# A change to a kernel

A Trainium2 kernel in raw Bass. Each change is traced through the code before it is run; then its result is given, and at the end why.

## The inputs

From the reference program:

~~~python
D_MODEL = 1024
BATCH = 1
SEQ = 1024
DEPTH = 1
MIX_WIDTH = 512
N_BRANCH = 4
MLA_HEADS = 8
QK_NOPE = 64
QK_ROPE = 32
V_HEAD = 64
Q_LORA = 384
KV_LORA = 256
ROPE_THETA = 10000.0
Q_BLOCK = 128
POOL_WINDOWS = (2, 4, 8, 16)
POOL_GROUP = MIX_WIDTH // 4
SSD_HEADS = 8
SSD_HEADDIM = 64
SSD_GROUPS = 2
SSD_STATE = 64
SSD_CHUNK = 128
CONV_WIDTH = 4
SSD_XBC = SSD_HEADS * SSD_HEADDIM + 2 * SSD_GROUPS * SSD_STATE
LRU_BLOCKS = 8
LRU_BLOCK = MIX_WIDTH // LRU_BLOCKS
LRU_C = 8.0
D_FF = 4 * D_MODEL
PLE_DIM = 256
EPS = 1e-6
SPLIT_SIZES = (Q_LORA, KV_LORA, QK_ROPE,
               MIX_WIDTH,
               MIX_WIDTH, SSD_XBC, SSD_HEADS,
               MIX_WIDTH, MIX_WIDTH,
               N_BRANCH * D_MODEL)
IN_COLS = sum(SPLIT_SIZES)
GRID_W = 64
CTX_LEN = 256
CHUNK = 64
GLA_HEADS = 4
GLA_DK = 64
GLA_DV = 128
GLA_GATE_RANK = 16
GLA_GATE_TAU = 16.0
RET_HEADS = 4
RET_DK = 128
RET_DV = 128
RET_GAMMA_EXP0 = 5
ROPE_BASE = 10000.0
N_EXPERTS = 16
EXPERT_FF = 1408
def setup_inputs(seed=0):
    out = dict(first_inputs(seed))
    for name, value in second_inputs(seed + 1).items():
        if name != "x":
            out[name + "_2"] = value
    return out
def setup_inputs(seed=0):
    import zlib
    import numpy as np
    out = dict(_drawn_inputs(seed))
    spreads = {}
    factors = {'q_norm': 8.0,
     'kv_norm': 8.0,
     'ssd_conv_b': 7.222,
     'lru_conv_b': 3.253,
     'lru_b_a': 64.0,
     'lru_b_i': 64.0,
     'g_ple': 7.845,
     'norm1_w_2': 4.745,
     'gla_gate_b_2': 5.283,
     'gla_norm_w_2': 8.0,
     'ret_norm_w_2': 8.0,
     'norm2_w_2': 6.914}
    for name, (base, spread) in spreads.items():
        noise = np.random.default_rng([zlib.crc32(name.encode()), seed]).standard_normal(out[name].shape)
        drawn = base * np.exp(spread * noise) if base else spread * noise
        out[name] = jnp.asarray(drawn.astype(out[name].dtype))
    for name, factor in factors.items():
        out[name] = (out[name] * factor).astype(out[name].dtype)
    return out
~~~

## The kernel

This version passes the check below. Parts that the changes do not touch are left out, as marked.

~~~python
from contextlib import ExitStack
import numpy as np
import concourse.bass as bass
from concourse import mybir
F32 = mybir.dt.float32
F32R = mybir.dt.float32r
I32 = mybir.dt.int32
U32 = mybir.dt.uint32
ALU = mybir.AluOpType
AF = mybir.ActivationFunctionType
AX = mybir.AxisListType
EPS = 1e-6
T = 1024
S = 1280
# ... lines 15 to 29 left out
class Count:
    def __init__(self):
        self.at, self.holder, self.strict = {}, {}, False
# ... lines 33 to 36 left out
    def bank(self, b, *event):
        was = self.holder.get(b, ("none",))
        self.holder[b] = event
# ... lines 40 to 43 left out
    def up(self, *event):
        self.n += self.by
        if event:
            self.count.at[event] = (self.sem, self.n)
        return self.sem, self.by
# ... lines 49 to 55 left out
    def wait_ge(self, sem, value):
        return self
    def then_inc(self, sem, by):
        return self
# ... lines 60 to 90 left out
def program(nc, I, out):
    ctx = ExitStack()
    on = Count()
# ... lines 94 to 120 left out
    bank = [ctx.enter_context(nc.psum_tensor(f"bank{i}", [128, 512], F32))[:, :] for i in range(8)]
# ... lines 122 to 128 left out
    def half(h):
        return slice(h * 512, h * 512 + 512)
# ... lines 131 to 138 left out
    res = sb("res", 8 * T)
    aq2 = sb("aq2", 2 * T)
    acq, ac2 = aq2[:, 0:T], aq2[:, T:2 * T]
# ... lines 142 to 146 left out
    XH, XL = sb("XH", 8 * T, F32R, c1), sb("XL", 8 * T, F32R, c1)
    first = on.first = sem("first").sem
    def xc(j):
        return res[:, j * T:(j + 1) * T]
# ... lines 151 to 161 left out
    N_OUT, N_FF, N_PLE, N_OUT2 = 92, 100, 132, N_IN2 + 29
    NT = len(tiles)
    w_raw = [dma_sem(f"w_raw{i}") for i in range(3)]
    w_hi, w_lo, w_used = sem("w_hi"), sem("w_lo"), sem("w_used")
    def w_load(e, n):
        if n >= NT:
            return
        src, K = tiles[n]
        if n >= 3:
            e.wait_ge(*on("w_lo", n - 3))
        e.dma_start(WR[:, n % 3 * 1024:n % 3 * 1024 + K * 128], src).then_inc(*w_raw[n % 3].up("w_raw", n))
    def w_split_hi(e, n):
# ... lines 174 to 177 left out
        if n >= 2:
            e.wait_ge(*on("w_used", n - 2))
        e.wait_ge(*on("w_raw", n))
        e.activation(hi, raw, AF.Copy).then_inc(*w_hi.up("w_hi", n))
    def w_split_lo(e, n):
# ... lines 183 to 187 left out
        e.tensor_tensor(WL[:, n % 2 * 1024:n % 2 * 1024 + m], raw, hi.bitcast(F32), ALU.subtract).then_inc(
            *w_lo.up("w_lo", n))
    def gemm_steps(e, n, x, a, b, bk, last, at_k=None):
# ... lines 191 to 202 left out
        mm.then_inc(*w_used.up("gemm", n, a))
        if last:
            on.at["w_used", n] = on.at["gemm", n, a]
    def gemm(*args):
        for _ in gemm_steps(*args):
            pass
    def rstd_pe(e, acc, n, banks, key):
        for h in range(0, n, 512):
            b, m = banks[h // 512], min(512, n - h)
            e.wait_ge(*on.bank(b, *key, "mean", h // 512))
            e.matmul(bank[b][:, 0:m], ones, acc[:, h:h + m], start=True, stop=True).then_inc(
                *pe_norm.up(*key, "sum", h // 512))
    def rstd_act(e, r, D, n, banks, key):
        if act_norm.n:
            e.wait_ge(*act_norm.now)
        e.activation(warm, cn("eps"), AF.Ln).then_inc(*act_norm.up())
        for h in range(0, n, 512):
            b, m = banks[h // 512], min(512, n - h)
            e.wait_ge(*on(*key, "sum", h // 512))
            e.activation(r[:, h:h + m], bank[b][:, 0:m], AF.Ln, scale=1.0 / D, bias=cn("eps")).then_inc(
                *act_norm.up(*key, "mean", h // 512))
        for h in range(0, n, 512):
            m = min(512, n - h)
            e.wait_ge(*on(*key, "mean", h // 512))
            e.activation(r[:, h:h + m], r[:, h:h + m], AF.Exp, scale=-0.5).then_inc(
                *act_norm.up(*key, "rstd", h // 512))
# ... lines 229 to 248 left out
    def first_pe(e):
        e.wait_ge(*on("par"))
        e.wait_ge(*on("a0.sum", 7))
        rstd_pe(e, acq, T, (0, 1), ("a0",))
    def first_act(e):
        for j in range(8):
            e.wait_ge(*on("x", j // 2))
            if j > 2:
                e.wait_ge(*on("a0.sum", j - 2))
            dst = acq if j == 0 else sq[:, j % 2 * T:j % 2 * T + T]
            e.activation(dst, xc(j), AF.Square).then_inc(*a0_act.up("a0.sq", j))
# ... lines 260 to 263 left out
        for h in range(2):
            for j in range(8):
                e.wait_ge(*on("a0.x", h, j))
                o = j * T + h * 512
                e.activation(XH[:, o:o + 512], xc(j)[:, half(h)], AF.Copy).then_inc(*a0_act.up("a0.hi", h, j))
        e.wait_ge(*on("par"))
        e.activation(cf, pr("cc", 0, 16), AF.Tanh, scale=0.5).then_inc(*a0_act.up("a0.cf"))
    def first_dve(e):
        for j in range(1, 8):
# ... lines 273 to 275 left out
            e.tensor_tensor(acq, acq, sq[:, j % 2 * T:j % 2 * T + T], ALU.add).then_inc(*a0_dve.up("a0.sum", j))
        def low(h, j):
            if j % 2 == 0:
                o = j * T + h * 512
                e.wait_ge(*on("a0.hi", h, j))
                e.tensor_tensor(XL[:, o:o + 512], xc(j)[:, half(h)], XH[:, o:o + 512].bitcast(F32),
                                ALU.subtract).then_inc(*a0_dve.up("a0.lo", h, j))
# ... lines 283 to 294 left out
    def first_pool(e):
        w_split_lo(e, 0)
        w_split_lo(e, 1)
        for h in range(2):
            for j in range(1, 8, 2):
                o = j * T + h * 512
                e.wait_ge(*on("a0.hi", h, j))
                e.tensor_tensor(XL[:, o:o + 512], xc(j)[:, half(h)], XH[:, o:o + 512].bitcast(F32),
                                ALU.subtract).then_inc(*a0_pool.up("a0.lo", h, j))
# ... lines 304 to 318 left out
    def inproj_act(e):
        for m in range(60):
            for h in range(2):
                if h == 0 or m >= 28:
                    e.wait_ge(*on("gemm", m, h * 512))
# ... lines 324 to 330 left out
    def inproj_dve(e):
        for m in range(60):
            for h in range(2):
                if h == 1 and m < 28:
                    e.wait_ge(*on("gemm", m, 512))
# ... lines 336 to 415 left out
    def attention_pe(e, st):
# ... lines 417 to 423 left out
        for s, key in enumerate(("q", "kv")):
            e.wait_ge(*on("mla.sum", s))
# ... lines 426 to 596 left out
        V = mla_dve
# ... lines 598 to 667 left out
        V = mla_dve
# ... lines 669 to 685 left out
        V = mla_dve
# ... lines 687 to 891 left out
        V = ssd_dve
# ... lines 893 to 961 left out
    def ssd_dve_(e, st):
        V = ssd_dve
# ... lines 964 to 973 left out
        e.tensor_tensor(deN, bank[7][:, 0:64], acN, ALU.subtract).then_inc(*V.up("ssd.de"))
# ... lines 975 to 1031 left out
    def ssd_pre_dve(e, h):
        V = ssd_dve
        g, i = h // 4, h % 2
        Lh, Mh = (a[:, i * T:(i + 1) * T] for a in LM[h // 2 % 2])
        for k in range(2):
# ... lines 1037 to 1039 left out
            for cc in range(4 * k, 4 * k + 4):
                e.tensor_scalar(Lh[:, cc * 128:cc * 128 + 128], bank[B_S[0][k]][:, cc % 4 * 128:cc % 4 * 128 + 128],
                                acN[:, cc * 8 + h:cc * 8 + h + 1], 0.0, ALU.subtract, ALU.min).then_inc(
# ... lines 1043 to 1132 left out
        V = lru_dve
# ... lines 1134 to 1222 left out
    def pool_dve(e, st):
        V = pl_dve
        for g in range(4):
# ... lines 1226 to 1240 left out
            e.tensor_tensor(d[:, 16:32], d[:, 16:32], rw[:, 16:32], ALU.subtract).then_inc(*V.up())
            e.scalar_tensor_tensor(d[:, 32:], cur[:, 32:], 1.0 / (2 << g), rw[:, 32:], ALU.mult, ALU.subtract).then_inc(
# ... lines 1243 to 1247 left out
    YH, YL = sb("YH", 8 * T, F32R, c2), sb("YL", 8 * T, F32R, c2)
# ... lines 1249 to 1254 left out
    br_act, br_dve, br_pool = sem("act_branch"), sem("dve_branch"), sem("pool_branch")
    ff_pe, ff_act, ff_dve, ff_pool = sem("pe_ff"), sem("act_ff"), sem("dve_ff"), sem("pool_ff")
# ... lines 1257 to 1270 left out
    rN = stg[:, T:2 * T]
# ... lines 1272 to 1282 left out
    def branch_sp(e):
# ... lines 1284 to 1287 left out
        for n in range(32):
            b, m = divmod(n, 8)
            w_load(e, 60 + n + 3)
# ... lines 1291 to 1298 left out
        for m in range(8):
            for h in range(2):
                if m:
                    e.wait_ge(*on("wo.ev", m - 1, h))
                e.dma_start(ac2[:, half(h)], I["xT"][m][:, half(h)]).then_inc(*d_xin[h].up("wo.x", m, h))
            if m < 5:
                w_load(e, N_OUT + m + 3)
# ... lines 1306 to 1310 left out
            e.wait_ge(*on("br.ylo", n - 4))
        e.dma_start(tj(yr, n % 4), D_y[n]).then_inc(*d_yin[n % 4].up("br.y", n))
    def branch_pe(e):
        for n in range(32):
            b, m = divmod(n, 8)
            off = b % 2 * 4 * T
            for h in range(2):
                bk = (2 * n + h) % 8
                e.wait_ge(*on.bank(bk, "br.ev", n, h))
                gemm(e, 60 + n, xs(T, off=off), h * 512, h * 512 + 512, bk, h == 1,
# ... lines 1321 to 1327 stand in the diff
    def branch_y_act(e, b, j):
        n = 4 * b + j
        o = (b % 2 * 4 + j) * T
        e.wait_ge(*on("br.y", n))
        if b > 1:
            e.wait_ge(*on("w_used", 60 + 8 * (b - 2) + 7))
        e.activation(XH[:, o:o + T], tj(yr, n % 4), AF.Copy).then_inc(*br_act.up("br.yhi", n))
    def branch_act(e):
        join(e, "pool")
# ... lines 1337 to 1339 left out
        for n in range(32):
            b, m = divmod(n, 8)
# ... lines 1342 to 1345 left out
        for h in range(2):
            for j in range(8):
                o = j * T + h * 512
                e.wait_ge(*on("br.acc", 24 + j, h))
                e.wait_ge(*on("w_used", 91))
                e.activation(XH[:, o:o + 512], mrg[:, o:o + 512], AF.Copy).then_inc(*br_act.up("wo.hi", h, j))
        e.wait_ge(*on("wo.lo", 1, 7))
        for m in range(8):
            if m < 6:
                w_split_hi(e, N_OUT + m + 2)
# ... lines 1356 to 1370 stand in the diff
        e.activation(YH[:, o:o + 512], xc(m)[:, half(h)], AF.Copy, scale=pr(gain, m)).then_inc(*A.up(nxt + ".hi", h, m))
    def next_lo(e, V, nxt, gain, m, h):
        o = m * T + h * 512
        e.wait_ge(*on(nxt + ".hi", h, m))
        e.scalar_tensor_tensor(YL[:, o:o + 512], xc(m)[:, half(h)], pr(gain, m), YH[:, o:o + 512].bitcast(F32),
                               ALU.mult, ALU.subtract).then_inc(*V.up(nxt + ".lo", h, m))
    def sum_sq_act(e, A, key, m, h):
        q = 2 * m + h
        e.wait_ge(*on(key + ".res", m, h))
        if m:
            if q >= 6:
                e.wait_ge(*on(key + ".q_free", q - 4))
            e.activation(q_slot(q), xc(m)[:, half(h)], AF.Square).then_inc(*A.up(key + ".sq", m, h))
        else:
            e.activation(acq[:, half(h)], xc(m)[:, half(h)], AF.Square).then_inc(*A.up(key + ".sq", m, h))
    def branch_dve(e):
        V = br_dve
        join(e, "pool")
        join(e, "inproj")
        def y_lo(b, j):
# ... lines 1391 to 1393 left out
            e.tensor_tensor(XL[:, o:o + T], tj(yr, n % 4), XH[:, o:o + T].bitcast(F32), ALU.subtract).then_inc(
# ... lines 1395 to 1397 left out
        for n in range(32):
            b, m = divmod(n, 8)
# ... lines 1400 to 1403 left out
            for h in range(2):
                bk = (2 * n + h) % 8
                dst = mrg[:, m * T + h * 512:m * T + h * 512 + 512]
                e.wait_ge(*on("gemm", 60 + n, h * 512))
                e.wait_ge(*on("br.g", n))
                e.scalar_tensor_tensor(g_[:, half(h)] if b else dst, g_[:, half(h)], 1.0, bank[bk][:, :], ALU.add,
                                       ALU.mult).then_inc(*V.up("br.ev", n, h))
# ... lines 1411 to 1414 left out
        def low(h, j):
            if j % 2 == 0:
                o = j * T + h * 512
                e.wait_ge(*on("wo.hi", h, j))
                e.tensor_tensor(XL[:, o:o + 512], mrg[:, o:o + 512], XH[:, o:o + 512].bitcast(F32),
                                ALU.subtract).then_inc(*V.up("wo.lo", h, j))
        for h in range(2):
            for j in range(8):
                low(h, j)
        for m in range(8):
# ... lines 1425 to 1446 stand in the diff
        q = 2 * m + h - lag
        if 2 <= q < 16:
            e.wait_ge(*on(key + ".sq", q // 2, q % 2))
            a = acq[:, half(q % 2)]
            e.tensor_tensor(a, a, q_slot(q), ALU.add).then_inc(*V.up(key + ".q_free", q))
            on.at[key + ".sum",] = on.at[key + ".q_free", q]
    def branch_pool(e):
        for n in range(32):
            w_split_lo(e, 62 + n)
        for h in range(2):
            for j in range(1, 8, 2):
                o = j * T + h * 512
                e.wait_ge(*on("wo.hi", h, j))
                e.tensor_tensor(XL[:, o:o + 512], mrg[:, o:o + 512], XH[:, o:o + 512].bitcast(F32),
                                ALU.subtract).then_inc(*br_pool.up("wo.lo", h, j))
        for m in range(6):
# ... lines 1463 to 1477 stand in the diff
        return -(-base[name] // 32) * 32
    def quarter(a, k):
        return a[:, k * 512:k * 512 + 512]
    YLf, XHf, XLf = (placed(f"{n}f", addr(n), 8 * T) for n in ("YL", "XH", "XL"))
    FACTOR_AT = {B11: range(4), B21: range(4, 8), T1: range(8, 12), B22: range(12, 16), T2: range(0, 8, 2),
                 T3: range(8, 16, 2), T4: range(1, 9, 2)}
    def FH(i, k):
        return quarter(XH if i in (T2, T3, T4) else YH, FACTOR_AT[i][k])
# ... lines 1486 to 1492 stand in the diff
                          placed("aqr", addr("aq2"), 2048, F32R))
    UH_ = [quarter(WH, 0), quarter(WH, 1), quarter(WRr, 0), quarter(WH, 2), quarter(WH, 3), quarter(aqr, 2)]
    UL_ = [quarter(WL, 0), quarter(WL, 1), quarter(WRr, 1), quarter(WL, 2), quarter(WL, 3), quarter(aqr, 3)]
    last_h, last_l = (quarter(XH, 15), quarter(aqr, 0)), (quarter(XL, 15), quarter(aqr, 1))
    US = [a11, a12, quarter(WRf, 1), quarter(WLf, 2), quarter(WLf, 3), s3_at, a22]
    UP_SUM = {2: (a21, a22, ALU.add), 3: (US[2], a11, ALU.subtract), 4: (a12, US[3], ALU.subtract),
              5: (a11, a21, ALU.subtract)}
    def UH(n, i):
        return last_h[n % 2] if i == 6 else UH_[i]
# ... lines 1502 to 1504 left out
    def rN_(h):
        return rN[:, half(h)]
    UP_OUT = ((0, 0), (0, 1), (1, 1), (1, 0))
    def up_slot_free(e, n, b):
        if n:
            e.wait_ge(*on("h.out", 2 * n - 2 + UP_OUT[b][0], UP_OUT[b][1]))
        else:
            e.wait_ge(*on("w_used", N_FF - 1))
    def up_load(e, n):
        for t in range(2):
            if n == 0:
                e.wait_ge(*on("w_lo", (97, 99)[t]))
            else:
                for i in (4, 5):
                    e.wait_ge(*on("up.sum", n - 1, i))
# ... lines 1520 to 1522 left out
    def up_unit_free(e, n, i):
        if i == 6:
            e.wait_ge(*(on("up.mm", n - 2, 6) if n > 1 else on("ff", "sum", 1) if n else on("w_used", N_FF - 1)))
        elif n:
            e.wait_ge(*on("up.mm", n - 1, i))
        else:
            e.wait_ge(*(on("w_used", 98), on("w_used", 98), on("w_lo", 98), on("w_used", 99), on("w_used", 99),
                        on("wo.ev", 7, 1))[i])
    def up_sum(e, n, i):
        p, q, op = UP_SUM[i]
        for t in range(2):
            e.wait_ge(*on("up.raw", n, t))
        if i == 5:
            e.wait_ge(*(on("up.lo", n - 1, 5) if n else on("w_used", N_FF - 1)))
        else:
            up_unit_free(e, n, i)
        if i in (3, 4):
            e.wait_ge(*on("up.sum", n, i - 1))
        e.tensor_tensor(US[i], p, q, op).then_inc(*ff_dve.up("up.sum", n, i))
    def up_hi(e, n, i):
        if i in UP_SUM:
            e.wait_ge(*on("up.sum", n, i))
        else:
            e.wait_ge(*on("up.raw", n, i // 6))
        if i in (0, 1, 5, 6):
            up_unit_free(e, n, i)
        e.activation(UH(n, i), US[i], AF.Copy).then_inc(*ff_act.up("up.hi", n, i))
    def up_lo(e, n, i):
        e.wait_ge(*on("up.hi", n, i))
        if i in (2, 3):
            e.wait_ge(*on("up.sum", n, i + 1))
        e.tensor_tensor(UL(n, i), US[i], UH(n, i).bitcast(F32), ALU.subtract).then_inc(*ff_pool.up("up.lo", n, i))
    def block_of(m, h):
        return ((B11, None), (B21, B22))[m // 4][h], m % 4
    def gain(m, h):
        return xc(m)[:, half(h)], pr("g_mlp", m)
    def block_hi(e, m, h):
        i, k = block_of(m, h)
        if i is None:
            factor_hi(e, T1, k)
            return
        x, g = gain(m, h)
        e.wait_ge(*on("wo.res", m, h))
        e.activation(FH(i, k), x, AF.Copy, scale=g).then_inc(*br_act.up("ff.phi", i, k))
    def block_lo(e, m, h):
        i, k = block_of(m, h)
        if i is None:
            e.wait_ge(*on("wo.res", k, 1))
            e.tensor_tensor(FS(T1, k), xc(k)[:, half(1)], xc(k)[:, half(0)], ALU.subtract).then_inc(
                *br_dve.up("ff.psum", T1, k))
            e.wait_ge(*on("ff.phi", T1, k))
            e.scalar_tensor_tensor(FL(T1, k), FS(T1, k), pr("g_mlp", k), FH(T1, k).bitcast(F32), ALU.mult,
                                   ALU.subtract).then_inc(*br_dve.up("ff.plo", T1, k))
            return
        x, g = gain(m, h)
        e.wait_ge(*on("ff.phi", i, k))
        e.scalar_tensor_tensor(FL(i, k), x, g, FH(i, k).bitcast(F32), ALU.mult, ALU.subtract).then_inc(
# ... lines 1580 to 1609 stand in the diff
        q, k = divmod(j, 8)
        if q == 0:
            e.wait_ge(*on("up.mm", 15, (0, 1, 2, 4)[k // 2]))
        elif q == 1:
            e.wait_ge(*on("up.mm", 15, 6))
            for o in UP_OUT:
                e.wait_ge(*on("h.out", 30 + o[0], o[1]))
        else:
            e.wait_ge(*on("w_used", N_FF + 8 * q - 9))
        for h in range(2):
            e.wait_ge(*on("h.out", j, h))
        e.dma_start(DS[q % 2][:, k * T:(k + 1) * T], D_f[j]).then_inc(*d_fin[k].up("h.in", j))
    def down_hi(e, j):
        q, k = divmod(j, 8)
        e.wait_ge(*on("h.in", j))
        e.activation(DH[q % 2][:, k * T:(k + 1) * T], DS[q % 2][:, k * T:(k + 1) * T], AF.Copy).then_inc(
            *ff_act.up("ff.fhi", j))
    def down_lo(e, s, j):
        q, k = divmod(j, 8)
# ... lines 1629 to 1634 stand in the diff
        t, h = UP_OUT[b]
        e.wait_ge(*on("up.sq", n, b))
        e.dma_start(D_f[2 * n + t][:, half(h)], c_slots[b]).then_inc(*d_hout[b].up("h.out", 2 * n + t, h))
    def ff_sp(e):
        up_load(e, 1)
        for n in range(15):
            if n:
                up_store(e, n - 1, 3)
            up_store(e, n, 0)
            if n < 14:
                up_load(e, n + 2)
            up_store(e, n, 1)
            up_store(e, n, 2)
        for t in (0, 2):
            for i in (4, 5):
                e.wait_ge(*on("up.sum", 15, i))
            for i in (0, 1, 6):
# ... lines 1652 to 1685 stand in the diff
                e.wait_ge(*on.bank(bk, "up.free", n, i))
                e.wait_ge(*on("up.lo", n, i))
                for k in range(4):
                    if n == 0:
                        e.wait_ge(*on("ff.plo", i, k))
                    whi, wlo = (w(n, i)[:, k * 128:k * 128 + 128] for w in (UH, UL))
                    xhi, xlo = FH(i, k), FL(i, k)
                    e.matmul(bank[bk][:, :], whi, xhi, start=k == 0, stop=False)
# ... lines 1694 to 1701 stand in the diff
                for i in range(2):
                    for h in range(2):
                        e.wait_ge(*on("ada.diag", i))
                        e.wait_ge(*on.bank(4 + 2 * i + h, "ada.ev", 47, i))
                        for k in range(4):
                            o = (4 * h + k) * 128
                            mm = e.matmul(bank[4 + 2 * i + h][:, k * 128:k * 128 + 128], ones, (ac2, acq)[i][:, o:o + 128],
                                          start=True, stop=True)
                        mm.then_inc(*ff_pe.up("ada.bc", i, h))
            for h in range(2):
                bk = (2 * t + h) % 4
                e.wait_ge(*on.bank(bk, "ff.ev", t, h))
                gemm(e, N_FF + t, xs(T, DH[q % 2], DL[q % 2]), h * 512, h * 512 + 512, bk, h == 1,
                     (lambda k: e.wait_ge(*on("ff.flo", 8 * q + k))) if m == 0 else None)
    def up_keep(e, n):
        e.wait_ge(*(on("up.ev", n - 1, 3) if n else on("w_used", N_FF - 1)))
        e.wait_ge(*on("up.mm", n, 0))
        e.activation(first_kept, bank[up_bank(n, 0)][:, :], AF.Copy).then_inc(*ff_act.up("up.free", n, 0))
    def up_square(e, n, b):
        e.wait_ge(*on("up.ev", n, b))
# ... lines 1722 to 1737 stand in the diff
                up_hi(e, n + 1, i)
            up_square(e, n, 0)
            up_hi(e, n + 1, 2)
            up_hi(e, n + 1, 3)
            up_square(e, n, 1)
            up_hi(e, n + 1, 4)
            up_square(e, n, 2)
            up_hi(e, n + 1, 5)
            up_square(e, n, 3)
        up_keep(e, 15)
        down_hi(e, 0)
# ... lines 1749 to 1768 stand in the diff
                    if t == 24 and h == 0:
                        e.wait_ge(*on("w_used", N_FF + 23))
                    next_hi(e, A, "ff", "ple", "g_ple", m, h)
# ... lines 1772 to 1782 stand in the diff
            def relu(b):
                e.wait_ge(*V.now)
                e.scalar_tensor_tensor(c_slots[b], c_slots[b], 0.0, rN_(UP_OUT[b][1]), ALU.max, ALU.mult).then_inc(
                    *V.up("up.ev", n, b))
            e.wait_ge(*on("up.mm", n, 1))
            e.wait_ge(*on("up.free", n, 0))
            e.wait_ge(*on("ff", "rstd", 1))
            up_slot_free(e, n, 0)
            e.tensor_tensor(c11, p1, first_kept, ALU.add).then_inc(*V.up("up.free", n, 1))
            relu(0)
            if n < 15:
                up_sum(e, n + 1, 2)
            else:
                down_lo(e, V, 0)
                down_lo(e, V, 1)
# ... lines 1798 to 1803 left out
            if n < 15:
                up_sum(e, n + 1, 3)
# ... lines 1806 to 1809 left out
            if n < 15:
                up_sum(e, n + 1, 4)
                up_sum(e, n + 1, 5)
            else:
                down_lo(e, V, 4)
                down_lo(e, V, 5)
# ... lines 1816 to 1829 left out
        for i in range(2):
            for k in range(8):
                e.tensor_scalar((ac2, acq)[i][:, k * 128:k * 128 + 128], ident, cf[:, 2 * k + i:2 * k + i + 1], None,
                                ALU.mult).then_inc(*V.up("ada.diag", i))
        for t in range(32):
            q, m = divmod(t, 8)
            a = list(ada_of(t))
            for h in range(2):
                for i in a[2 * h:2 * h + 2]:
                    ada_dve(e, i)
                rs = xc(m)[:, half(h)]
                e.wait_ge(*on("gemm", N_FF + t, h * 512))
                e.tensor_tensor(rs, rs, bank[(2 * t + h) % 4][:, :], ALU.add).then_inc(*V.up("ff.ev", t, h))
                if q == 3:
                    on.at["ff.res", m, h] = V.now
                    sum_sq_dve(e, V, "ff", m, h)
                    next_lo(e, V, "ple", "g_ple", m, h)
        sum_sq_dve(e, V, "ff", 8, 0)
# ... lines 1848 to 1851 left out
    def ada_dve(e, a):
        V = ff_dve
        raw = (ac2, acq)[a % 2]
        e.wait_ge(*on("ada", a))
        for i in range(2):
            to = mod[:, a, i:i + 1]
            for h in range(2):
                if a == 0:
                    e.wait_ge(*on("ada.bc", i, h))
                e.wait_ge(*V.now)
                e.tensor_tensor_reduce(quarter(stg, h), raw[:, half(h)], bank[4 + 2 * i + h][:, :], 1.0,
# ... lines 1863 to 1878 stand in the diff
        w_split_lo(e, N_FF)
        down_lo(e, ff_pool, 2)
# ... lines 1881 to 1888 stand in the diff
        e.dma_start(pT, I["pT"]).then_inc(*d_p.up("pT"))
        for t in range(len(PLE)):
            w_load(e, N_PLE + t + 3)
    def ple_bank(t, i):
        return (sum(8 if two else 2 for two, _ in PLE[:t]) + i) % 8
    def ple_pe(e):
        for t, (two, m) in enumerate(PLE):
            if two:
                gemm_p(e, t, m)
                continue
            for h in range(2):
                bk = ple_bank(t, h)
                e.wait_ge(*on.bank(bk, "ple.ev", m, h))
                gemm(e, N_PLE + t, xs(T, YH, YL), h * 512, h * 512 + 512, bk, h == 1,
                     (lambda k: e.wait_ge(*on("ple.lo", h, k))) if m == 0 else None)
                if m + h == 0:
                    norm_pe(e, NORM_PLE)
    def gemm_p(e, t, q):
        n = N_PLE + t
        e.wait_ge(*on("w_lo", n))
        e.wait_ge(*on("ple.plo", 3))
        for i in range(8):
            m, h = 4 * q + i // 2, i % 2
            bk = ple_bank(t, i)
            e.wait_ge(*on.bank(bk, "ple.pw", m, h))
            for k in range(2):
# ... lines 1915 to 1917 left out
                e.matmul(bank[bk][:, :], whi, xhi, start=k == 0, stop=False)
                e.matmul(bank[bk][:, :], whi, xlo, start=False, stop=False)
                mm = e.matmul(bank[bk][:, :], wlo, xhi, start=False, stop=k == 1)
            mm.then_inc(*w_used.up("ple.mm", m, h))
        on.at["w_used", n] = on.at["ple.mm", m, h]
    def ple_act(e):
        A = pl2_act
        rstd_act(e, rN, 1024, T, (6, 7), ("ple",))
# ... lines 1926 to 1929 left out
        def squares(m):
            for h in range(2):
                i = 2 * m + h
                e.wait_ge(*on("ple.res", m, h))
                if m:
                    if i > 2:
                        e.wait_ge(*on("ple.add", i - 1, 0))
                    e.activation(zs[:, half(0)], xc(m)[:, half(h)], AF.Square).then_inc(*A.up("ple.sq", i, 0))
                    if i > 2:
                        e.wait_ge(*on("ple.add", i - 1, 1))
                    e.activation(zs[:, half(1)], xc(m)[:, half(h)], AF.Square, scale=pr("g_final", m)).then_inc(
                        *A.up("ple.sq", i, 1))
                else:
                    e.activation(acq[:, half(h)], xc(m)[:, half(h)], AF.Square).then_inc(*A.up("ple.sq", i, 0))
                    e.activation(ac2[:, half(h)], xc(m)[:, half(h)], AF.Square, scale=pr("g_final", m)).then_inc(
                        *A.up("ple.sq", i, 1))
        for t, (two, m) in enumerate(PLE):
# ... lines 1947 to 1956 left out
            for h in range(2):
                e.wait_ge(*on("ple.ev", m, h))
# ... lines 1959 to 1962 left out
    def ple_dve(e):
        V = pl2_dve
        for h in range(4):
            e.wait_ge(*on("ple.phi", h))
            e.tensor_tensor(PL[:, half(h)], pT[:, half(h)], PH[:, half(h)].bitcast(F32), ALU.subtract).then_inc(
# ... lines 1968 to 1974 left out
        for t, (two, m) in enumerate(PLE):
            if two:
                continue
            for h in range(2):
                q = q_slot(h)
                e.wait_ge(*on("gemm", N_PLE + t, h * 512))
                e.wait_ge(*on("ple", "rstd", h))
                if m:
                    e.wait_ge(*on("ple.res", m - 1, h))
                e.tensor_tensor(q, bank[ple_bank(t, h)][:, :], rN[:, half(h)], ALU.mult).then_inc(*V.up("ple.ev", m, h))
            for h in range(2):
# ... lines 1986 to 1991 left out
                e.scalar_tensor_tensor(rs, q, 0.5, rs, ALU.mult, ALU.add).then_inc(*V.up("ple.res", m, h))
# ... lines 1993 to 2015 left out
        return sum(len(s) for s in SEG[:1 + max(1, *(order2.index(m) for m in ms))])
# ... lines 2017 to 2026 left out
    def in2_act(e):
        for n, s in IN2_UNITS:
            a, b = SEG[n][s]
            if s != 1:
                e.wait_ge(*on("gemm", N_IN2 + n, a))
# ... lines 2032 to 2038 left out
    def in2_dve(e):
        for n, s in IN2_UNITS:
            a, b = SEG[n][s]
            if s == 1:
                e.wait_ge(*on("gemm", N_IN2 + n, a))
# ... lines 2044 to 2063 left out
    def fin_sp(e, st):
# ... lines 2065 to 2071 left out
        for j in range(8):
# ... lines 2073 to 2076 left out
            e.dma_start(D_xb[j], xc(j)).then_inc(*d_xb[j % 4].up("xb_out", j))
    def fin_pe(e, st):
        e.wait_ge(*on("ple.sum"))
        rstd_pe(e, acq, T, (6, 7), ("fin",))
        for h in range(2):
            e.wait_ge(*on.bank(4 + h, "fin.msq", h))
            e.matmul(bank[4 + h][:, :], ones, ac2[:, half(h)], start=True, stop=True).then_inc(*f_pe.up("fin.sum2", h))
# ... lines 2084 to 2086 left out
        e.wait_ge(*on("cx.sum"))
# ... lines 2088 to 2092 left out
    CX_SQ = {3: (ac2[:, 0:512], 0, 512), 5: (ac2[:, 512:1024], 512, 1024), 7: (rc_[:, 0:512], 1024, 1536),
             9: (rc_[:, 512:768], 1536, 1792), 11: (stg2[:, 1024:1280], 1792, 2048)}
    def fin_act(e, st):
# ... lines 2096 to 2099 left out
        for h in range(2):
            e.wait_ge(*on("fin", "sum", h))
            e.activation(acq[:, half(h)], bank[6 + h][:, :], AF.Ln, scale=1.0 / 1024, bias=cn("eps")).then_inc(
# ... lines 2103 to 2109 left out
        for i in range(16):
# ... lines 2111 to 2115 left out
            if i in CX_SQ:
                e.wait_ge(*on("cx"))
                to, a, b = CX_SQ[i]
                e.activation(to, cx[:, a:b], AF.Square).then_inc(*A.up("cx.sq", a))
            if i in (13, 14):
                e.wait_ge(*on("fin", "mean", i - 13))
                e.activation(acq[:, half(i - 13)], acq[:, half(i - 13)], AF.Exp, scale=-0.5).then_inc(
# ... lines 2123 to 2132 left out
    def fin_dve(e, st):
        V = f_dve
# ... lines 2135 to 2143 left out
        def low(i):
            if i >= 0:
# ... lines 2146 to 2148 left out
                e.scalar_tensor_tensor(XL2[:, o:o + 512], hb_[:, i % 4 * 512:i % 4 * 512 + 512], mod[:, j, 0:1],
                                       XH2[:, o:o + 512].bitcast(F32), ALU.add, ALU.subtract).then_inc(
# ... lines 2151 to 2160 left out
        e.tensor_tensor(ac2[:, 0:512], ac2[:, 0:512], ac2[:, 512:1024], ALU.add).then_inc(*V.up())
        e.wait_ge(*V.now)
        e.tensor_tensor(ac2[:, 0:512], ac2[:, 0:512], rc_[:, 0:512], ALU.add).then_inc(*V.up())
        e.wait_ge(*V.now)
        e.tensor_tensor(rc_[:, 0:256], ac2[:, 0:256], ac2[:, 256:512], ALU.add).then_inc(*V.up())
# ... lines 2166 to 2168 left out
        e.tensor_tensor(rc_[:, 0:256], rc_[:, 0:256], stg2[:, 1024:1280], ALU.add).then_inc(*V.up("cx.sum"))
        st.upto("fin")
        st.upto("fin2")
        for j in range(8):
# ... lines 2173 to 2179 left out
            e.tensor_tensor(XL2[:, j * S + T:j * S + S], cj, XH2[:, j * S + T:j * S + S].bitcast(F32),
                            ALU.subtract).then_inc(*V.up("cx.lo", j))
        for j in range(8):
            st.upto("xb", j)
            e.scalar_tensor_tensor(xc(j), xc(j), pr("g_final", j), acq, ALU.mult, ALU.mult).then_inc(*V.up("xb", j))
# ... lines 2185 to 2436 left out
    def gla_dve_(e, st):
        V = gla_dve
        join(e, "fin")
        for rc in range(2):
# ... lines 2441 to 2446 left out
            for d in range(2):
# ... lines 2448 to 2452 left out
                e.tensor_tensor(gb_, gb_, gke, ALU.subtract).then_inc(*V.up())
# ... lines 2454 to 2466 left out
                e.tensor_tensor(v3(gke), bb, bb[:, :, eo:eo + 1].broadcast_to([128, 10, 128]), ALU.subtract).then_inc(
# ... lines 2468 to 2474 left out
                for J in range(4):
                    qJ = gJ[:, J * T:(J + 1) * T]
                    e.tensor_tensor(v3(qJ), bb[:, 0:8, :],
                                    bb[:, 0:8, 32 * J + ro:32 * J + ro + 1].broadcast_to([128, 8, 128]),
                                    ALU.subtract).then_inc(*V.up())
# ... lines 2480 to 2484 left out
                e.tensor_tensor(gkp.rearrange("p (m i) -> p m i", i=32), kb, kb[:, :, ro:ro + 1].broadcast_to([128, 32, 32]),
                                ALU.subtract).then_inc(*V.up())
# ... lines 2487 to 2569 left out
    def ret_load_sp(e, h, *names):
        i = h % 2
        M, D = rmem[i], d_ret[i]
# ... lines 2573 to 2786 left out
        V, M = ret_dve, rmem[h % 2]
# ... lines 2788 to 2796 left out
        V = ret_dve
# ... lines 2798 to 2872 left out
    def ret_states_dve(e, h):
        V, Ss = ret_dve, rmem[h % 2]["Ss"]
# ... lines 2875 to 2877 left out
        for n0, n in G8:
            for d in range(2):
                e.wait_ge(*on("ret.U", h, d, n0))
                for q in range(n0, n0 + n):
                    u_ = bank[d if n0 else 6 + d][:, (q - n0) * 128:(q - n0) * 128 + 128]
                    i0 = state_slot(d, q + 1, ORDERS[d][q + 1])
                    to = Ss[d][:, i0 * 128:i0 * 128 + 128]
                    if q == 0:
                        e.tensor_copy(to, u_).then_inc(*V.up())
# ... lines 2887 to 2896 left out
        V, M = ret_dve, rmem[h % 2]
# ... lines 2898 to 2931 left out
    def out2_sp(e):
        join(e, "ret")
        for j in range(8):
            e.wait_ge(*on("xb_out", j))
            e.dma_start(xc(j), D_xb[j]).then_inc(*d_xb2.up("out2.xb"))
# ... lines 2937 to 2939 left out
        e.dma_start(D_m5.rearrange("o (a b) -> (o a) b", a=8), ac2[0:8, 0:128]).then_inc(*d_m5.up("m5"))
# ... lines 2941 to 2957 left out
    def out2_pe(e):
# ... lines 2959 to 2962 left out
        for m in range(8):
            for h in range(2):
                bk = (2 * m + h) % 8
                e.wait_ge(*on.bank(bk, "out2.ev", m, h))
# ... lines 2967 to 2973 left out
        for j in range(8):
            for h in range(2):
                r4_ = slice(j % 4 * 32, j % 4 * 32 + 32)
                e.wait_ge(*on("out2.res", j, h))
                e.matmul(bank[2 + h][r4_, :], wrs[:, j * 32:j * 32 + 32], xc(j)[:, half(h)], start=j < 4,
                         stop=j > 4)
        e.wait_ge(*on("out2.sum"))
        for h in range(2):
            e.matmul(bank[2 + h][0:32, :], w9, acq[:, half(h)], start=False, stop=True).then_inc(*P.up("out2.lgp", h))
# ... lines 2983 to 3043 left out
    def out2_dve(e):
        V = o2_dve
# ... lines 3046 to 3053 left out
        e.tensor_copy(ac2[0:8, 0:128], bank[7][0:8, 0:128]).then_inc(*V.up("out2.m5"))
        w3 = wr_.rearrange("p (j e) -> p j e", e=16)
        e.memset(ac2[:, 256:512], 0.0).then_inc(*V.up())
# ... lines 3057 to 3067 left out
        for m in range(8):
            for h in range(2):
                rs = xc(m)[:, half(h)]
                e.wait_ge(*on("gemm", N_OUT2 + m, h * 512))
                e.wait_ge(*on("out2.xb"))
                e.scalar_tensor_tensor(rs, bank[(2 * m + h) % 8][:, :], mod[:, 16 + m, 0:1], rs, ALU.mult,
                                       ALU.add).then_inc(*V.up("out2.ev", m, h))
# ... lines 3075 to 3092 left out
        e.tensor_tensor(a3, a3, b3(mx, 16), ALU.subtract).then_inc(*V.up("out2.sub"))
# ... lines 3094 to 3115 left out
    def out2_lo(e, s, h, j):
        o = j * T + h * 512
        e.wait_ge(*on("out2.hi", h, j))
        e.tensor_tensor(XL3[:, o:o + 512], out2_in(j)[:, half(h)], XH3[:, o:o + 512].bitcast(F32), ALU.subtract).then_inc(
            *s.up("out2.lo", h, j))
    def out2_pool(e):
# ... lines 3122 to 3128 left out
        for j in range(8):
            e.tensor_tensor(tj(h2, j), xc(j), acq, ALU.mult).then_inc(*o2_pool.up("out2.x", j))
# ... lines 3131 to 3154 left out
    def e_lo(e, n):
        e.wait_ge(*on("e.hi", n))
        e.tensor_tensor(EL[n % NR], ER[n % NR], eh(n).bitcast(F32), ALU.subtract).then_inc(
# ... lines 3158 to 3298 left out
    def turn_x_dve(e, x):
        for q in range(2):
            o = x % 2 * 1024 + q * 512
            e.wait_ge(*on("x.hi", x, q))
            e.tensor_tensor(XEL[:, o:o + 512], bank[6 + q][:, :], XEH[:, o:o + 512].bitcast(F32), ALU.subtract).then_inc(
                *x_dve.up("x.lo", x, q))
    def turn_h_dve(e, x, q):
        cols, n = ht(q)
        e.wait_ge(*on("h.hi", x, q))
        e.tensor_tensor(HL[:, cols], bank[4 + q % 2][:, 0:n], HH[:, cols].bitcast(F32), ALU.subtract).then_inc(
# ... lines 3309 to 3317 left out
        V = x_dve
# ... lines 3319 to 3481 left out
    on.holder = {}
    on.strict = True
# ... lines 3484 to 3638 left out
    arrays, I = {}, {}
# ... lines 3640 to 3642 left out
        I[name] = nc.dram_tensor(f"in_{name}_dram", a.shape, _mybir.dt.from_np(a.dtype), kind="ExternalInput").ap()
# ... lines 3644 to 3647 left out
~~~

## The check

Each version is built for the chip and then run in the instruction-level simulator with its race detector on. The run must end, and the outputs must be finite and agree with the reference within bounds. A version can fail by a data race, a semaphore race, a deadlock, NaN or inf, wrong values, a read of memory that it has not written, or a refusal by the build. The simulator fills memory that was never written with NaN and refuses most reads of bytes that still belong to an earlier tile.

## Change 1, to the kernel above

~~~diff
--- before.py
+++ after.py
@@ -1321,7 +1321,7 @@
                      (lambda k: e.wait_ge(*on("br.ylo", 4 * b + k))) if m + h == 0 else None)
         for m in range(8):
             for h in range(2):
-                bk = (2 * m + h) % 8
+                bk = 4 + (2 * m + h) % 4
                 e.wait_ge(*on.bank(bk, "wo.ev", m, h))
                 gemm(e, N_OUT + m, xs(T), h * 512, h * 512 + 512, bk, h == 1,
                      (lambda k: e.wait_ge(*on("wo.lo", h, k))) if m == 0 else None)
@@ -1356,15 +1356,11 @@
             for h in range(2):
                 block_hi(e, m, h)
                 sum_sq_act(e, br_act, "wo", m, h)
+                if h == 0 and m in (4, 5):
+                    factor_b12(e, m - 4)
                 if m == 7 and h == 0:
-                    up_hi(e, 0, 0)
-                    up_hi(e, 0, 1)
-                    for k in range(4):
-                        factor_b12(e, k)
-                    up_hi(e, 0, 2)
-                    for k in range(3):
-                        factor_hi(e, T3, k)
-                        factor_hi(e, T2, k)
+                    first_factors_act(e)
+                    factor_b12(e, 3)
     def next_hi(e, A, key, nxt, gain, m, h):
         o = m * T + h * 512
         e.wait_ge(*on(key + ".res", m, h))
@@ -1425,22 +1421,30 @@
             for h in range(2):
                 e.wait_ge(*on("gemm", N_OUT + m, h * 512))
                 e.wait_ge(*on("wo.x", m, h))
-                e.scalar_tensor_tensor(xc(m)[:, half(h)], bank[(2 * m + h) % 8][:, :], 0.5, ac2[:, half(h)],
+                e.scalar_tensor_tensor(xc(m)[:, half(h)], bank[4 + (2 * m + h) % 4][:, :], 0.5, ac2[:, half(h)],
                                        ALU.mult, ALU.add).then_inc(*V.up("wo.ev", m, h))
                 on.at["wo.res", m, h] = on.at["wo.ev", m, h]
                 if m == 7 and h == 1:
-                    for k in range(3):
-                        factor_sum(e, T4, k)
+                    up_sum(e, 0, 3)
+                    up_sum(e, 0, 4)
+                    factor_lo(e, T3, 2)
+                    factor_lo(e, T2, 2)
+                    factor_sum(e, T4, 2)
+                    factor_sum(e, T3, 3)
+                    factor_sum(e, T2, 3)
+                    factor_lo(e, T3, 3)
+                    factor_lo(e, T2, 3)
                 sum_sq_dve(e, V, "wo", m, h)
                 if m + h == 0:
                     e.wait_ge(*on("wo.lo", 1, 7))
                 block_lo(e, m, h)
-                if m == 7:
-                    if h == 0:
-                        up_sum(e, 0, 2)
-                    for k in (3,) if h else range(3):
-                        factor_sum(e, T3, k)
-                        factor_sum(e, T2, k)
+                if m == 4 and h == 1:
+                    for i in (T3, T2, T4):
+                        factor_sum(e, i, 0)
+                if m == 5 and h == 1:
+                    factor_sum(e, T3, 1)
+                if m == 7 and h == 0:
+                    first_factors_dve(e)
         factor_sum(e, T4, 3)
         sum_sq_dve(e, V, "wo", 8, 0)
     def sum_sq_dve(e, V, key, m, h, lag=1):
@@ -1463,15 +1467,18 @@
             w_split_lo(e, N_OUT + m + 2)
         up_lo(e, 0, 0)
         up_lo(e, 0, 1)
-        for k in range(3):
-            factor_lo(e, br_pool, T3, k)
     def norm_pe(e, key):
         e.wait_ge(*on(key[0] + ".sum"))
         rstd_pe(e, acq, T, (6, 7), (key[1],))
     NORM_FF, NORM_PLE = ("wo", "ff"), ("ff", "ple")
     B11, B21, T1, T2, B22, T3, T4 = range(7)
     def up_bank(n, i):
-        return (7 * n + i) % 8
+        return (6, 7, 2, 5, 3, 0, 4, 1)[(7 * n + i) % 8]
+    SUM_BANK = {T3: (0, 3, 0, 0), T2: (1, 4, 1, 4), T4: (2, 5, 3, 1)}
+    SUM_FREE = {(T3, 0): ("wo.ev", 2, 0), (T2, 0): ("wo.ev", 2, 0), (T4, 0): ("wo.ev", 2, 0), (T3, 1): ("wo.ev", 2, 0),
+                (T2, 1): ("wo.ev", 6, 0), (T4, 1): ("wo.ev", 6, 1), (T3, 2): ("ff.plo", T3, 0), (T2, 2): ("ff.plo", T2, 0),
+                (T4, 2): ("ff.plo", T3, 1), (T3, 3): ("ff.plo", T3, 2), (T2, 3): ("ff.plo", T2, 1),
+                (T4, 3): ("ff.plo", T2, 2)}
     def placed(name, addr, n, dt=F32):
         return nc.alloc_sbuf_tensor_at(name, [128, n], dt, offset=addr)[:, :]
     def addr(name):
@@ -1486,7 +1493,7 @@
     def FL(i, k):
         return quarter(XL if i in (T2, T3, T4) else YL, FACTOR_AT[i][k])
     def FS(i, k):
-        return quarter(XLf if i in (T2, T3, T4) else YLf, FACTOR_AT[i][k])
+        return bank[SUM_BANK[i][k]][:, :] if i in SUM_BANK else quarter(YLf, FACTOR_AT[i][k])
     first_kept, c_slots, s3_at = quarter(XHf, 9), [quarter(XHf, 11), *(quarter(XLf, k) for k in (9, 11, 13))], quarter(XHf, 13)
     a21, a22, a11, a12 = (quarter(WR, k) for k in range(4))
     WRr, WRf, WLf, aqr = (placed("WRr", addr("WR") + 8192, 1024, F32R), WR[:, 2048:3072], placed("WLf", addr("WL"), 2048),
@@ -1580,30 +1587,48 @@
             *br_dve.up("ff.plo", i, k))
     def factor_b12(e, k):
         x, g = gain(k, 1)
-        e.wait_ge(*on("gemm", N_OUT + 7, 0))
+        e.wait_ge(*on("wo.res", k, 1))
+        e.wait_ge(*on(*SUM_FREE[T3, k]))
+        if k == 3:
+            e.wait_ge(*on("ff.psum", T2, 2))
         e.activation(FS(T3, k), x, AF.Copy, scale=g).then_inc(*br_act.up("ff.b12", k))
     def factor_sum(e, i, k):
-        m, h, to, op = {T3: (k + 4, 1, FS(T3, k), ALU.subtract), T2: (k, 0, FS(T3, k), ALU.add),
-                        T4: (k + 4, 0, FS(T2, k), ALU.subtract)}[i]
+        m, h, was, op = {T3: (k + 4, 1, T3, ALU.subtract), T2: (k, 0, T3, ALU.add), T4: (k + 4, 0, T2, ALU.subtract)}[i]
         x, g = gain(m, h)
         e.wait_ge(*on("wo.res", m, h))
-        if i == T3:
-            e.wait_ge(*on("ff.b12", k))
-        elif i == T2:
-            e.wait_ge(*on("ff.psum", T3, k))
-        else:
-            e.wait_ge(*on("ff.psum", T2, k))
-            e.wait_ge(*on("w_used", N_FF - 1))
-        e.scalar_tensor_tensor(FS(i, k), x, g, to, ALU.mult, op).then_inc(*br_dve.up("ff.psum", i, k))
+        e.wait_ge(*(on("ff.b12", k) if i == T3 else on("ff.psum", was, k)))
+        e.wait_ge(*on(*SUM_FREE[i, k]))
+        e.scalar_tensor_tensor(FS(i, k), x, g, FS(was, k), ALU.mult, op).then_inc(*br_dve.up("ff.psum", i, k))
     def factor_hi(e, i, k):
         e.wait_ge(*on("ff.psum", i, k))
+        if i in SUM_BANK:
+            e.wait_ge(*(on("w_used", N_FF - 1) if i == T4 else on("gemm", N_OUT + 7, 0)))
         scale = {"scale": pr("g_mlp", k)} if i == T1 else {}
         e.activation(FH(i, k), FS(i, k), AF.Copy, **scale).then_inc(*br_act.up("ff.phi", i, k))
-    def factor_lo(e, s, i, k):
+    def factor_lo(e, i, k):
         e.wait_ge(*on("ff.phi", i, k))
-        if i in (T2, T3):
-            e.wait_ge(*on("ff.psum", T4 if i == T2 else T2, k))
-        e.tensor_tensor(FL(i, k), FS(i, k), FH(i, k).bitcast(F32), ALU.subtract).then_inc(*s.up("ff.plo", i, k))
+        e.tensor_tensor(FL(i, k), FS(i, k), FH(i, k).bitcast(F32), ALU.subtract).then_inc(*br_dve.up("ff.plo", i, k))
+    def first_factors_act(e):
+        up_hi(e, 0, 0)
+        up_hi(e, 0, 1)
+        factor_hi(e, T3, 0)
+        factor_hi(e, T2, 0)
+        factor_hi(e, T3, 1)
+        up_hi(e, 0, 2)
+        factor_b12(e, 2)
+        factor_hi(e, T2, 1)
+        factor_hi(e, T3, 2)
+        factor_hi(e, T2, 2)
+    def first_factors_dve(e):
+        up_sum(e, 0, 2)
+        factor_lo(e, T3, 0)
+        factor_lo(e, T2, 0)
+        factor_sum(e, T2, 1)
+        factor_lo(e, T3, 1)
+        factor_sum(e, T4, 1)
+        factor_lo(e, T2, 1)
+        factor_sum(e, T3, 2)
+        factor_sum(e, T2, 2)
     DH, DL = (YH, XH), (YL, XL)
     DS = (YLf, XLf)
     def down_load(e, j):
@@ -1629,6 +1654,9 @@
         e.wait_ge(*on("ff.fhi", j))
         e.tensor_tensor(DL[q % 2][:, k * T:(k + 1) * T], DS[q % 2][:, k * T:(k + 1) * T],
                         DH[q % 2][:, k * T:(k + 1) * T].bitcast(F32), ALU.subtract).then_inc(*s.up("ff.flo", j))
+    def down_at(t):
+        q, m = divmod(t, 8)
+        return range(8 * q + 8 + 2 * m, 8 * q + 10 + 2 * m) if q < 3 and m < 4 else ()
     def ada_of(t):
         return range((t - 2) * 48 // 22, (t - 1) * 48 // 22) if 2 <= t < 24 else range(0)
     def up_store(e, n, b):
@@ -1652,34 +1680,32 @@
                 e.wait_ge(*on("up.lo", 15, i))
             w_load(e, N_FF + t)
         up_store(e, 14, 3)
-        down_load(e, 0)
-        down_load(e, 1)
-        up_store(e, 15, 0)
-        down_load(e, 2)
-        down_load(e, 3)
+        for k in range(4):
+            down_load(e, k)
         e.wait_ge(*on("up.mm", 15, 2))
         w_load(e, N_FF + 1)
         down_load(e, 4)
         down_load(e, 5)
-        up_store(e, 15, 1)
+        up_store(e, 15, 0)
         down_load(e, 6)
         down_load(e, 7)
-        up_store(e, 15, 2)
-        up_store(e, 15, 3)
+        for b in range(1, 4):
+            up_store(e, 15, b)
         for a in range(2):
             ada_load(e, a)
         for t in range(32):
-            q, m = divmod(t, 8)
+            for j in down_at(t):
+                down_load(e, j)
+            w_load(e, N_FF + t + 3)
             for a in ada_of(t):
                 if a + 2 < 48:
                     ada_load(e, a + 2)
-            w_load(e, N_FF + t + 3)
-            if q < 3:
-                down_load(e, 8 * q + 8 + m)
     def ada_load(e, m):
         e.wait_ge(*(on("ada.ev", m - 2, 1) if m > 1 else on("ada.bc", 1, 1)))
         e.dma_start((ac2, acq)[m % 2], I["w_ada"][m]).then_inc(*d_ada[m % 2].up("ada", m))
     def ff_pe_(e):
+        for bk, i, k in ((2, T4, 0), (5, T4, 1), (3, T4, 2), (0, T3, 3), (4, T2, 3), (1, T4, 3)):
+            on.holder[bk] = "ff.plo", i, k
         for n in range(16):
             for i in range(7):
                 bk = up_bank(n, i)
@@ -1694,8 +1720,9 @@
                     e.matmul(bank[bk][:, :], whi, xlo, start=False, stop=False)
                     mm = e.matmul(bank[bk][:, :], wlo, xhi, start=False, stop=k == 3)
                 mm.then_inc(*ff_pe.up("up.mm", n, i))
-                if n + i == 0:
-                    norm_pe(e, NORM_FF)
+                if n == 0 and i == 3:
+                    e.wait_ge(*on("wo.sum"))
+                    rstd_pe(e, acq, T, (4, 0), ("ff",))
         for t in range(32):
             q, m = divmod(t, 8)
             if t == 1:
@@ -1722,16 +1749,13 @@
         e.activation(c_slots[b], c_slots[b], AF.Square).then_inc(*ff_act.up("up.sq", n, b))
     def ff_act_(e):
         A = ff_act
-        for k in range(3):
-            factor_hi(e, T4, k)
-        factor_hi(e, T3, 3)
-        factor_hi(e, T2, 3)
-        factor_hi(e, T4, 3)
-        up_hi(e, 0, 3)
-        up_hi(e, 0, 4)
+        for i in (3, 4):
+            up_hi(e, 0, i)
+        for i, k in ((T3, 3), (T2, 3), (T4, 0), (T4, 1), (T4, 2), (T4, 3)):
+            factor_hi(e, i, k)
         up_hi(e, 0, 6)
         up_hi(e, 0, 5)
-        rstd_act(e, rN, 1024, T, (6, 7), ("ff",))
+        rstd_act(e, rN, 1024, T, (4, 0), ("ff",))
         for n in range(15):
             up_keep(e, n)
             for i in (0, 1, 6):
@@ -1749,20 +1773,22 @@
         down_hi(e, 1)
         e.wait_ge(*on("up.mm", 15, 1))
         w_split_hi(e, N_FF)
+        down_hi(e, 2)
+        down_hi(e, 3)
         up_square(e, 15, 0)
-        for k in (2, 3, 4, 5):
-            down_hi(e, k)
+        down_hi(e, 4)
+        down_hi(e, 5)
         up_square(e, 15, 1)
+        down_hi(e, 6)
+        down_hi(e, 7)
+        up_square(e, 15, 2)
         e.wait_ge(*on("up.mm", 15, 4))
         w_split_hi(e, N_FF + 1)
-        for k in (6, 7):
-            down_hi(e, k)
-        up_square(e, 15, 2)
         up_square(e, 15, 3)
         for t in range(32):
             q, m = divmod(t, 8)
-            if q < 3:
-                down_hi(e, 8 * q + 8 + m)
+            for j in down_at(t):
+                down_hi(e, j)
             w_split_hi(e, N_FF + t + 2)
             if q == 3:
                 for h in range(2):
@@ -1772,11 +1798,11 @@
                     sum_sq_act(e, A, "ff", m, h)
     def ff_dve_(e):
         V = ff_dve
-        up_sum(e, 0, 3)
-        factor_lo(e, V, T2, 3)
-        up_sum(e, 0, 4)
+        factor_lo(e, T4, 0)
+        factor_lo(e, T4, 1)
         up_sum(e, 0, 5)
-        factor_lo(e, V, T3, 3)
+        factor_lo(e, T4, 2)
+        factor_lo(e, T4, 3)
         for n in range(16):
             p1, p2, p3, p4, p5, p6 = (bank[up_bank(n, i)][:, :] for i in range(1, 7))
             c11, c12, c22, c21 = c_slots
@@ -1863,16 +1889,8 @@
                                        to if h else pr("b_ada", a), ALU.mult, ALU.add, to).then_inc(
                     *V.up("ada.ev", a, i))
     def ff_pool_(e):
-        for k in range(3):
-            factor_lo(e, ff_pool, T2, k)
-        for i in (2, 3, 4):
+        for i in (2, 3, 4, 6, 5):
             up_lo(e, 0, i)
-        factor_lo(e, ff_pool, T4, 0)
-        factor_lo(e, ff_pool, T4, 1)
-        up_lo(e, 0, 6)
-        up_lo(e, 0, 5)
-        factor_lo(e, ff_pool, T4, 2)
-        factor_lo(e, ff_pool, T4, 3)
         for n in range(1, 16):
             for i in (0, 1, 6, 2, 3, 4, 5):
                 up_lo(e, n, i)
@@ -1881,8 +1899,8 @@
         down_lo(e, ff_pool, 3)
         w_split_lo(e, N_FF + 1)
         for t in range(32):
-            if t < 24:
-                down_lo(e, ff_pool, 8 + t)
+            for j in down_at(t):
+                down_lo(e, ff_pool, j)
             w_split_lo(e, N_FF + t + 2)
     def ple_sp(e):
         join(e, "ff")
~~~

### Trace

1. Hunks in order.
- `branch_pe`: wo banks become `4 + (2m+h) % 4`.
- `branch_act`: `factor_b12` at m=4, 5; `first_factors_act` and `factor_b12(3)` at (7,0).
- `branch_dve`: the matching read bank; factor sums and lows moved in.
- `branch_pool`: T3 lows removed.
- `up_bank` is permuted; `SUM_BANK` and `SUM_FREE` are new.
- `FS` puts T2, T3, T4 in PSUM.
- The `factor_*` helpers get new waits, with `br_dve` for every low.
- `down_at`: two slices per tile. The `ff_sp` order changes.
- `ff_pe_` seeds `on.holder` and moves rstd after unit 3, into banks 4 and 0.
- `ff_act_`, `ff_dve_`, `ff_pool_` are reordered.

2. wo banks. m=0: 4,5; m=1: 6,7; m=6: 4,5; m=7: 6,7. DVE reads `bank[4 + (2 * m + h) % 4]`, the same. The branch loop ends with n=30 in 4,5 and n=31 in 6,7, and `on.bank` carries `br.ev`. (7,0) reuses bank 6 after `wo.ev` 5,0. It agrees.

3. Are the new PSUM operands legal? `factor_b12`: ACT writes fp32 PSUM. `factor_sum`: `x` is SBUF and `FS(was)` is the only PSUM tensor input. `factor_lo`: FS in PSUM, FH in SBUF. The Trainium skill's PSUM page allows VectorE one tensor input from PSUM and forbids GpSimd any; every Pool `factor_lo` is gone. Each slot is 512 fp32, one bank. Legal.

4. Bank 0 by hand. `b12(0)` waits `wo.ev` 2,0, a `br_dve` count later than `br.ev` 28, so the old branch result is consumed. The T3,0 sum works in place and T2,0 reads it. `b12(2)` waits `ff.plo` T3,0, after T2,0's sum in DVE count order. `b12(3)` waits `plo` T3,2 and also `psum` T2,2, the other reader. T3,3 follows `b12(3)`. No overwrite is early.

5. Banks 1 and 2. T2,0 in bank 1 is read by T4,0's sum at m=4. T2,2 waits `plo` T2,0. T4,3 waits `plo` T2,2; T4,2's sum also reads bank 1, issued after that low. Is it covered? T4,3 also waits `psum` T2,3, a later count than `psum` T4,2. Covered. T4,0 alone uses bank 2.

6. Banks 3, 4, 5. Bank 3: T3,1, then T4,2 after `plo` T3,1; T2,1's read precedes that low. Bank 4: T2,1 waits `wo.ev` 6,0, the last wo use; T2,3 waits `plo` T2,1, after T4,1's read. Bank 5: T4,1 waits `wo.ev` 6,1. Ordered.

7. Two engines reading one bank. ACT `factor_hi(T3,1)` reads bank 3, and DVE `factor_sum(T2,1)` reads it with only `psum` T3,1 behind both. The same holds for T2,1 in bank 4 against T4,1's sum. The skill's PSUM page says even read against read on one bank and quadrant collides on silicon. As a memory race, no write is involved and no value depends on the order; whether the check's detector counts such a pair is not printed. This remains a risk.

8. Seeded holders. Units 0..6 of n=0 use banks 6,7,2,5,3,0,4; n=1 unit 0 uses bank 1. Unit 2 waits `plo` T4,0, unit 3 T4,1, unit 4 T4,2. Rstd takes bank 4 behind `plo` T2,3, but T4,3's sum reads bank 4 after that low. Does PE overwrite it? `e.wait_ge(*on("wo.sum"))` comes first, and `wo.sum` is the last `sum_sq_dve(...8, 0)`, after `factor_sum(e, T4, 3)`. Closed. Bank 0 waits `plo` T3,3, likewise. Units 5 and 6 then wait the two `mean` events.

9. SBUF targets. T3 and T2 FH/FL are quarters 8,10,12,14 and 0,2,4,6: the h=0 halves. `gemm` N_OUT+7,0 is the last reader of those and `factor_hi` waits it; lows wait `phi`. T4 takes odd quarters 1..7 and waits `w_used` 99. Both regions are released.

10. Deadlock at m=7. ACT: up_hi 0, up_hi 1, hi T3,0, T2,0, T3,1, up_hi 2, b12(2), hi T2,1, T3,2, T2,2, b12(3). DVE: up_sum 2, lo T3,0, T2,0, sum T2,1, lo T3,1, sum T4,1, lo T2,1, sums T3,2 and T2,2. Lo T2,1 needs hi T2,1, behind b12(2), which needs `plo` T3,0, already issued. Sum T3,2 needs b12(2). b12(3) needs `plo` T3,2, which DVE issues after `wo.ev` 7,1, with PE bank 7 free from `wo.ev` 5,1. No cycle.

11. DVE lo T3,3 waits a `phi` issued in `ff_act_`. Before it ACT runs block_hi(7,1), the square with `q_free` 11 (already issued), up_hi 3 and up_hi 4; their sums 3 and 4 precede lo T3,3 on DVE. T3,3 and T2,3 highs precede the T4 ones; `psum` T4,3 comes after lo T2,3. Then up_hi 6 and 5 wait nothing from PE units 5 and 6, so rstd_act is reached. PE unit 3 waits `plo` T4,1, available. Acyclic.

12. Pool's up_lo 2 and 3 wait sums 3 and 4 before changing US[2] and US[3] in place; 4, 6, 5 have their highs. `WRr` quarter 0 is released through sum 2's `w_lo` 98.

13. End of the up phase. Units 105..111 (n=15) take banks 7,2,5,3,0,4,1; the down tile t=0 finds banks 0 and 1 held by `up.free` of n=15, which `on.bank` carries. SP loads 0..3 need `up.mm` 15,0 and 15,1; loads 4,5 need 15,2; ACT hi 2,3 precede square 0, and load 6 follows `up_store(15,0)`. Square 1 precedes hi 6. DVE lo 0 and 1 follow relu(0). The placement of lo 6 and 7 is in left-out lines; hi 6 and 7 need only `up.ev` 0 and 1.

14. `down_at`: t=0 gives 8,9; t=3 gives 14,15; t=8 gives 16,17; t=19 gives 30,31. Load 8 waits all n=15 stores, the last behind square 3 and so behind hi 7: `d_fin[k]` cannot be raised before the earlier wait is met. Load 16 waits `w_used` N_FF+7, whose weight high follows hi 15. Tile N_FF+7 was loaded at t=4. No cycle and no shared-count hazard.

15. Weighing. All bank reuse closes on named counts. The riskiest new access is rstd's write to bank 4 after T4,3's read, closed by the `wo.sum` wait. The residual doubt is the read-read bank sharing in step 7. The forecast is a pass.

Verdict before the run: it passes the check (chance of passing: 77 in 100).

### Result

The version failed with a data race.

~~~text
PsumBankConflict: PSUM bank conflict (core 0): DVE READ(bank3) and the earlier Activation READ(bank3) both use PSUM bank 3, partitions 0-31, and nothing orders them: the earlier instruction is Activation instruction #653 and engine DVE is only synchronized with Activation instructions through #652.
Prior Instruction I-21448 : ACT Activation wait:S[w_used]>=199 out=[dt.float32r@XH_set+5120:[[8192, 128], [1, 512]]] in=[dt.float32@bank3_set:[[512, 128], [1, 512]], 0, 1, 0] func=ActivationFunctionType.Copy  update:S[act_branch]++1
Current Instruction I-26495 : DVE TensorScalarPtr wait:S[dve_branch]>=178 out=[dt.float32@bank4_set:[[512, 128], [1, 512]]] in=[dt.float32@res_set+1024:[[8192, 128], [1, 512]], dt.float32@par_set+88:[[213, 128], [1, 1]], dt.float32@bank3_set:[[512, 128], [1, 512]]] op0=AluOpType.mult reverse0=False op1=AluOpType.add reverse1=False apply_transpose=False is_tensor_scalar_addr=False is_scalar_tensor_tensor=True is_tensor_tensor_scan=False negate_second_output=False  update:S[dve_branch]++1
~~~

## Trying a fix

Step 7 names this pair and leaves it open as a risk. Activation #653 reads `bank3` in `factor_hi(e, T3, 1)`. DVE's `factor_sum(e, T2, 1)` reads `bank3` and writes `bank4`, synchronized only through #652. Step 7's bank 4 pair, and bank 0's T3 highs at `k` 2 and 3, need the same order.

~~~diff
--- before.py
+++ after.py
@@ -1601,5 +1601,6 @@
         e.scalar_tensor_tensor(FS(i, k), x, g, FS(was, k), ALU.mult, op).then_inc(*br_dve.up("ff.psum", i, k))
     def factor_hi(e, i, k):
-        e.wait_ge(*on("ff.psum", i, k))
+        after = T2 if i == T3 else T4 if i == T2 and k < 2 else i
+        e.wait_ge(*on("ff.psum", after, k))
         if i in SUM_BANK:
             e.wait_ge(*(on("w_used", N_FF - 1) if i == T4 else on("gemm", N_OUT + 7, 0)))
~~~

Each T3 high now follows the T2 sum that reads its bank, and T2 highs 0 and 1 follow the T4 sums. T2 highs 2 and 3 keep the old wait: DVE runs their lows before those T4 sums, so a later wait there would deadlock. The new waits name sums that DVE issues before it needs the held highs, so no cycle appears. The remaining risk is a fault hidden later, in rstd's banks or the down phase with its left-out lines. Chance of passing: 79 in 100.

The patched version passed the check.

The run confirms that the new waits order the reported pair and leave no deadlock or further fault that the check finds; the patched version was not run on a chip. No run tested the bank 4 and bank 0 pairs alone. The patch cures the fault and keeps PSUM slots and queue orders. It gives up the overlap of the held highs with the other reader. At `k` 0 the wait is redundant. The printed code shows no further place to mend.

## Why change 1 failed

The rule that decides the case comes from the Trainium skill's PSUM page, and the message enforces it: two engines on one bank and quadrant need an order, reads included. Before the change `FS` lay in SBUF, where two engines may read one slot together.

A chip could be harmed when the reads overlap: the page reports `PSUM_COLLISION`, status 1004, and mostly wrong data for read with read (this kernel not run there).

The trace in hindsight. Step 7 found the exact pair and cited the skill's rule. It kept the pair only as a risk, arguing that "no write is involved and no value depends on the order". The page contradicts the second half, since colliding reads mostly return wrong data. Step 15 called rstd's write to bank 4 the riskiest access, demoted this pair to a residual doubt and forecast a pass.

Step 7 was also incomplete. It named bank 4's pair, but the same gap existed on bank 0, for T3,2's high against T2,2's sum and for T3,3's high against T2,3's sum. No run reported these further pairs; the new wait in the patched version orders all of them. T2,2 and T2,3 were ordered already, because their T4 sums follow a low that waits for the high. Steps 4 to 6 checked overwrites, which does not show a conflict between readers.

To carry over. When two engines touch one PSUM bank and quadrant, reads included and whatever columns they name, look for an order between the two accesses, by a wait of one on the other or by a chain of waits and queue order. Moving an intermediate from SBUF to PSUM brings this duty with it. A shared wait on the producer does not order its readers.
